# A change to a kernel

A Trainium2 kernel in Tile. Each change is traced through the code before it is run; then its result is given, and at the end why.

## The inputs

From the reference program:

~~~python
D_MODEL = 1024
BATCH = 1
SEQ = 256
DEPTH = 2
GRID_W = 64
CTX_LEN = 256
ATTN_HEAD_DIM = 64
ATTN_HEADS = 8
ATTN_KV_HEADS = 2
ATTN_Q_PER_KV = ATTN_HEADS // ATTN_KV_HEADS
ATTN_WIDTH = ATTN_HEADS * ATTN_HEAD_DIM
ATTN_KV_WIDTH = ATTN_KV_HEADS * ATTN_HEAD_DIM
Q_BLOCK = 128
ROPE_THETA = 10000.0
ROPE_AXIS_DIM = ATTN_HEAD_DIM // 2
GLA_HEADS = 4
GLA_DK = 64
GLA_DV = 128
GLA_K_WIDTH = GLA_HEADS * GLA_DK
GLA_V_WIDTH = GLA_HEADS * GLA_DV
GLA_GATE_RANK = 16
GLA_GATE_TEMP = 16.0
GLA_CHUNK = 64
SGU_GROUPS = 4
SGU_CHUNK = 128
SGU_WIDTH = 512
SGU_GROUP_DIM = SGU_WIDTH // SGU_GROUPS
DEEPNORM_ALPHA = (2 * DEPTH) ** 0.25
DEEPNORM_BETA = (8 * DEPTH) ** -0.25
EPS = 1e-6
SPLIT_SIZES = (
    ATTN_WIDTH, ATTN_KV_WIDTH, ATTN_KV_WIDTH, ATTN_WIDTH,
    GLA_K_WIDTH, GLA_K_WIDTH, GLA_V_WIDTH, GLA_GATE_RANK, GLA_GATE_RANK,
    GLA_V_WIDTH,
    SGU_WIDTH, SGU_WIDTH, SGU_WIDTH,
    D_MODEL, D_MODEL, D_MODEL,
)
PROJ_WIDTH = sum(SPLIT_SIZES)
DN_HEADS = 4
def setup_inputs(seed=0):
    out = dict(first_inputs(seed))
    for name, value in second_inputs(seed + 1).items():
        if name != "x":
            out[name + "_2"] = value
    return out
def setup_inputs(seed=0):
    import zlib
    import numpy as np
    out = dict(_drawn_inputs(seed))
    spreads = {}
    factors = {'ctx': 8.0,
     'c_ctx': 8.0,
     'b_ada': 8.0,
     'attn_q_norm': 8.0,
     'attn_k_norm': 8.0,
     'gla_a2_f': 8.0,
     'gla_ab_f': 8.0,
     'gla_a2_b': 8.0,
     'gla_ab_b': 8.0,
     'gla_o_norm': 64.0,
     'sgu_ln_g': 22.149,
     'sgu_ln_b': 45.73,
     'sgu_b': 42.216,
     'w_br_attn': 7.467,
     'cf_conv_b_2': 5.345,
     'cf_ln_w_2': 3.674,
     'cf_ln_b_2': 8.0,
     'gate_b_2': 8.0,
     'dn_norm_w_2': 3.077}
    for name, (base, spread) in spreads.items():
        noise = np.random.default_rng([zlib.crc32(name.encode()), seed]).standard_normal(out[name].shape)
        drawn = base * np.exp(spread * noise) if base else spread * noise
        out[name] = __import__('jax').numpy.asarray(drawn.astype(out[name].dtype))
    for name, factor in factors.items():
        out[name] = (out[name] * factor).astype(out[name].dtype)
    return out
~~~

## The kernel

This version passes the check below. Parts that the changes do not touch are left out, as marked.

~~~python
from contextlib import ExitStack, contextmanager, nullcontext
import numpy as np
import concourse.bass as bass
import concourse.tile as tile
from concourse import mybir
F32 = mybir.dt.float32
F32R = mybir.dt.float32r
I32 = mybir.dt.int32
U8 = mybir.dt.uint8
AF = mybir.ActivationFunctionType
ALU = mybir.AluOpType
AX = mybir.AxisListType
PSUM = bass.MemoryType.PSUM
P = 128
D = 1024
KT = 8
EPS = 1e-6
ALPHA = float(4.0 ** 0.25)
A_Q, A_K, A_V, A_G = 0, 512, 640, 768
G_Q, G_K, G_V, G_A, G_G = 1280, 1536, 1792, 2304, 2336
S_U, S_V, S_G = 2848, 3360, 3872
M_A, M_G, M_S = 4384, 5408, 6432
Q2, K2, V2, Z_A, AB2, CF_V, CF_G, Z_B, GT2 = 0, 512, 1024, 1536, 2048, 2064, 2576, 3088, 3600
def plan():
# ... lines 25 to 29 left out
        for part in range(3) if l else (2,):
            for k in range(8):
                keys.append(("ada", l, part, k))
    for l in range(2):
        def att():
            if l == 0:
                for kk in range(4):
                    keys.append(("mw", "w1", l, A_Q + 256, kk))
            for c0 in (A_K, A_Q, A_Q + 256) if l else (A_Q,):
                for kk in range(2):
                    keys.append(("mv", "w1", l, c0, kk))
        def sgu():
            for g in range(2):
                for kk in range(2):
                    keys.append(("mv", "w1", l, S_V + 256 * g, kk))
            for c0 in (S_U, S_G):
                for c in range(4):
                    keys.append(("st", "w1", l, c0 + 128 * c))
        def gla(g):
            keys.append(("st", "w1", l, G_K + 128 * g))
            for kk in range(2):
                keys.append(("mv", "w1", l, G_V + 256 * g, kk))
            keys.append(("st", "w1", l, G_Q + 128 * g))
        def gate(c0):
            for c in range(4):
                keys.append(("st", "w1", l, c0 + 128 * c))
        def branch(name, m0):
            for jj in range(4):
                keys.append(("br", name, l, jj))
                keys.append(("st", "w1", l, m0 + 256 * jj))
                keys.append(("st", "w1", l, m0 + 256 * jj + 128))
# ... lines 61 to 85 left out
PLAN = plan()
INDEX = {k: i for i, k in enumerate(PLAN)}
def ada_cols(part):
    return [2048 + 256 * q for q in range(4)] if part == 2 else [1024 * a + 512 * part + 256 * b for a in range(2) for b in range(2)]
def piece(key, mats):
    if key[0] == "aq":
        _, q, j = key
# ... lines 93 to 95 left out
        _, l, part, k = key
# ... lines 97 to 99 left out
        _, name, l, c0 = key
        return mats[name][l][:, c0:c0 + P].reshape(8, P, P).transpose(1, 0, 2).reshape(P, 1024)
    if key[0] == "mv":
        _, name, l, c0, kk = key
# ... lines 104 to 106 left out
        _, name, l, c0, kk = key
        w = mats[name][l][kk * 256:(kk + 1) * 256, c0:c0 + 512]
        return w.reshape(2, P, 512).transpose(1, 0, 2).reshape(P, 1024)
    _, name, l, jj = key
    w = mats[name][l][:, jj * 256:(jj + 1) * 256]
    return w.reshape(4, P, 2, P).transpose(1, 2, 0, 3).reshape(P, 1024)
COLS = {}
def _cols():
    at = 0
    def put(name, n):
        nonlocal at
        COLS[name] = (at, n)
        at += n
# ... lines 120 to 135 left out
NCOL = _cols()
HOLD = 1
PACES = [[4, 0, 12, 0], [6, 0, 12, 0]]
TL = 400
LATE = 3
PACE1 = 1
PACE2 = 1
TAPS = 5
SKIP = 4
PRE = 2
PREP = 3
class Builder:
    def __init__(self, nc, tc, io):
        self.nc, self.tc, self.io = nc, tc, io
        self.n = 0
        self.hold = {}
    def nm(self, s):
        self.n += 1
        return f"{s}_{self.n}"
    def t(self, pool, shape, dt=F32, tag=None, bufs=None):
        kw = {"tag": tag}
        if bufs is not None:
            kw["bufs"] = bufs
        return pool.tile(shape, dt, name=self.nm(tag), **kw)
    def big(self, shape, dt=F32, tag=None):
        if tag:
            return self.bigp.tile(shape, dt, name=self.nm(tag), tag=tag, bufs=1)
        return self.bigp.tile(shape, dt, name=self.nm("big"), tag="big")
    def ps(self, shape=(P, 512)):
        return self.psX.tile(list(shape), F32, name=self.nm("px"), tag="px")
    def psg(self, shape=(P, 512)):
        return self.psG.tile(list(shape), F32, name=self.nm("pg"), tag="pg")
    def pa(self):
        return self.psA.tile([P, 512], F32, name=self.nm("pa"), tag="pa")
    def split(self, h, l, src):
        self.nc.scalar.copy(h, src)
        self.nc.vector.tensor_tensor(l, src, h.bitcast(F32), ALU.subtract)
    def mm(self, out, lhsT, rhs, start, stop):
        self.last_mm = self.nc.tensor.matmul(out, lhsT, rhs, start=start, stop=stop).ins
    def mm3(self, out, lh, ll, rh, rl, start, stop):
        self.mm(out, lh, rh, start, False)
        self.mm(out, lh, rl, False, False)
        self.mm(out, ll, rh, False, stop)
    def tr(self, out, in_):
        k = in_.shape[0]
        self.nc.tensor.transpose(out, in_, self.ident[:k, :k])
    def urgent(self):
        return self.tc.high_priority(offset=3000)
    def raw(self, key, pool=None):
        raw = self.t(pool, [P, 1024], tag="araw", bufs=8) if pool else self.t(self.wpool, [P, 1024], tag="raw", bufs=3)
        self.nc.sync.dma_start(raw, self.io["W"][INDEX[key]])
        return raw
    def weight(self, key, pool=None, name="", calm=False):
        hold = self.hold.pop(key, ())
        with nullcontext(), self.behind(*hold):
            raw = self.raw(key)
        with self.urgent(), self.behind(*hold):
            h = self.t(pool or self.wpool, [P, 1024], F32R, tag="wh" + name)
            l = self.t(pool or self.wpool, [P, 1024], F32R, tag="wl" + name)
            self.split(h, l, raw)
        return h, l
# ... lines 197 to 214 left out
    def col(self, name):
        a, n = COLS[name]
        return self.cols[:, a:a + n]
    def gemm_st(self, key, t0, tn, width=P):
        h, l = self.weight(key)
        ps = self.psg()
        out = ps[:, :tn]
        for k in range(KT):
            self.mm3(out, h[:, k * P:(k + 1) * P], l[:, k * P:(k + 1) * P],
                     self.hTh[:, k, t0:t0 + tn], self.hTl[:, k, t0:t0 + tn], k == 0, k == KT - 1)
        return out
# ... lines 226 to 242 left out
    def gemm_part(self, kk, w, actT, banks):
        for k in range(2):
            rh, rl = (x[:, k * 512:(k + 1) * 512] for x in w)
            for i in range(4):
                sh, sl = (x[:, kk * 2 + k, i * P:(i + 1) * P] for x in actT)
                self.mm(banks[i], sh, rh, kk + k == 0, False)
                self.mm(banks[i], sl, rh, False, False)
                self.mm(banks[i], sh, rl, False, kk + k == 4)
                if k:
                    yield i, banks[i]
    def build(self):
        nc, tc, io = self.nc, self.tc, self.io
        self.filler = iter(())
        with tc.tile_pool(name="const", bufs=1) as cp, \
                tc.tile_pool(name="w", bufs=3) as wpool, \
                tc.tile_pool(name="small", bufs=4) as small, \
                tc.tile_pool(name="psG", bufs=2, space=PSUM) as psG, \
                tc.tile_pool(name="psA", bufs=1, space=PSUM) as self.psA, \
                tc.tile_pool(name="psX", bufs=5, space=PSUM) as psX:
            self.cp, self.wpool, self.small, self.psG, self.psX = cp, wpool, small, psG, psX
            first = cp.tile([P, 17], F32, name="first")
            nc.scalar.dma_start(first, io["first"])
            cc, self.upper = first[:, 0:16], first[:, 16:17]
            self.ident = cp.tile([P, P], F32, name="ident")
            nc.scalar.dma_start(self.ident, io["ident"])
            sg = cp.tile([P, 16], F32, name="csg")
            nc.scalar.activation(sg, cc, AF.Sigmoid)
            self.sc = cp.tile([P, 8, 32], F32, name="sc")
            nc.vector.memset(self.sc, 0.0)
            nc.vector.tensor_tensor(self.sc[:, :, 0:2], cc.rearrange("p (a b) -> p a b", b=2), sg.rearrange("p (a b) -> p a b", b=2), ALU.mult)
            con = cp.tile([P, 3 * P + 32], F32, name="con")
            self.con = con
            self.U1, self.L1, self.ones = (con[:, i * P:(i + 1) * P] for i in range(3))
            self.id32 = con[:, 3 * P:]
            self.maskc = cp.tile([P, 5, 2, 32], U8, name="maskc")
            self.mask = cp.tile([P, 5, 32], U8, name="mask")
            self.zero = cp.tile([P, 32], F32, name="zero")
            nc.vector.memset(self.zero, 0.0)
            self.cols = cp.tile([P, NCOL], F32, name="cols")
            self.rope = cp.tile([P, 2, 2, 64], F32, name="rope")
            self.eps = cp.tile([P, 1], F32, name="eps")
            nc.vector.memset(self.eps, EPS)
            self.one = cp.tile([P, 1], F32, name="one")
            nc.vector.memset(self.one, 1.0)
            self.inv512 = cp.tile([P, P], F32, name="inv512")
            nc.vector.memset(self.inv512, 1.0 / 512.0)
            with tc.tile_pool(name="act", bufs=1) as self.act, tc.tile_pool(name="big", bufs=3) as self.bigp:
                self.first_block()
            self.second_block()
            self.act2.release()
            self.xp.release()
    def first_block(self):
        self.hTh = self.t(self.act, [P, KT, 512], F32R, tag="hTh")
        self.hTl = self.t(self.act, [P, KT, 512], F32R, tag="hTl")
        self.paT = self.t(self.act, [33, 512], tag="paT")
        self.nc.vector.memset(self.paT[32:33, :], 1.0)
        with self.tc.tile_pool(name="start", bufs=1) as sp:
            self.start(sp)
        self.trunk(0)
        self.xp = self.tc.alloc_tile_pool(name="x2", bufs=1, side="right")
        self.x2 = [self.t(self.xp, [P, D], tag=f"x2{i}") for i in range(2)]
        self.trunk(1)
    def start(self, sp):
        nc, io = self.nc, self.io
        xT = self.t(sp, [P, KT, 512], tag="xT")
        mod = self.t(sp, [P, 2, 8, 2], tag="mod")
        rows = self.t(sp, [P, 4, P], tag="rows")
        nc.scalar.dma_start(rows, io["bq"])
        actT = self.hTh, self.hTl
        self.early = [self.ps() for _ in range(4)]
        pa, wa, w = self.ps(), None, None
        for q in range(4):
            ks = range(2 * q, 2 * q + 2)
            self.ada_quarter(sp, q, rows[:, q], mod)
            nc.sync.dma_start(xT[:, 2 * q:2 * q + 2], io["xT"][:, 2 * q:2 * q + 2])
            if q == 0:
                wa = self.decay_weights(sp, 0)
            else:
                for _ in self.gemm_part(q - 1, w, actT, self.early):
                    pass
                self.decay_part(pa, wa, 0, 512, range(2 * q - 2, 2 * q))
            if q < 3:
                w = self.weight(("mw", "w1", 0, A_Q + 256, q), calm=True)
            for k in ks:
                v = xT[:, k, 0:256]
                nc.vector.tensor_scalar(v, v, mod[:, 1, k, 1:2], mod[:, 0, k, 1:2], ALU.mult, ALU.add)
                v = xT[:, k, 256:512]
                nc.scalar.activation(v, v, AF.Identity, bias=mod[:, 0, k, 0:1], scale=mod[:, 1, k, 0:1])
                self.split(self.hTh[:, k, :], self.hTl[:, k, :], xT[:, k, :])
        nc.sync.dma_start(self.con, io["con"])
        nc.sync.dma_start(self.cols, io["cols"])
        nc.sync.dma_start(self.rope, io["rope"])
        for name, to in (("mask", self.mask), ("maskc", self.maskc)):
            m = self.t(sp, list(to.shape), tag=name)
            nc.sync.dma_start(m, io[name])
            nc.gpsimd.tensor_copy(to, m)
        self.decay_part(pa, wa, 0, 512, range(6, 8))
    def ada_quarter(self, pool, q, row, mod):
        nc = self.nc
        ps = self.pa()
        for j in range(4):
            raw = self.raw(("aq", q, j), pool)
            for k in (2 * j, 2 * j + 1):
                for g in range(4):
                    o = k % 2 * 512 + g * P
                    nc.tensor.matmul(ps[32 * g:32 * g + 32, :P], self.sc[:, k, :], raw[:, o:o + P],
                                     start=k == 0, stop=k == 7, tile_position=(0, 32 * g))
        nc.vector.scalar_tensor_tensor(row, ps[:, :P], self.upper, row, ALU.add, ALU.add)
        pt = self.psg()
        self.tr(pt[:, :P], row)
        nc.vector.tensor_copy(mod[:, :, 2 * q:2 * q + 2, :], pt[:, :P].rearrange("p (a c v) -> p a c v", a=2, c=2)[..., 0:2])
    def ada_part(self, pool, l, part, out):
        nc = self.nc
        row = self.t(pool, [P, 256], tag="arow")
        nc.scalar.dma_start(row, self.io["bada"][l, part])
        ps = self.pa()
        for k in range(8):
            raw = self.raw(("ada", l, part, k))
            for q in range(4):
                self.nc.tensor.matmul(ps[32 * q:32 * q + 32, :256], self.sc[:, k, :], raw[:, 256 * q:256 * (q + 1)],
                                      start=k == 0, stop=k == 7, tile_position=(0, 32 * q))
            if k < 7:
                yield
        if part == 2:
            nc.vector.tensor_tensor(row, ps[:, :256], row, ALU.add)
            for v in ((0, 1) if l == 0 else (0,)):
                for q2 in range(2):
                    pt = self.psg()
                    for b in range(2):
                        r = 32 * (2 * q2 + b) + v
                        self.mm(pt[:, b * 256:(b + 1) * 256], self.ident[:, r:r + 1].to_broadcast([P, P]), row, True, True)
                    nc.scalar.activation(out[v][:, q2 * 512:(q2 + 1) * 512], pt, AF.Copy, scale=0.5)
        else:
            nc.vector.scalar_tensor_tensor(row, ps[:, :256], self.upper, row, ALU.add, ALU.add)
            pt = self.psg()
            for c in range(2):
                self.tr(pt[:, c * P:(c + 1) * P], row[:, c * P:(c + 1) * P])
            for a in range(2):
                src = pt[:, :256].rearrange("p (c a b v) -> p a b c v", c=2, a=2, b=2)[:, a, :, :, 0:2]
                dst = out[:, a, 4 * part:4 * part + 4, :].rearrange("p (b c) v -> p b c v", b=2)
                nc.vector.tensor_copy(dst, src)
        yield
    def trunk(self, l):
        nc, tc, io = self.nc, self.tc, self.io
        self.T0, self.TN = (0, 512) if l == 0 else (256, 256)
        self.tiles = [0, 1, 2, 3] if l == 0 else [2, 3]
        TN = self.TN
        with tc.tile_pool(name=f"m{l}", bufs=1) as mp:
            self.mp = mp
            if l == 0:
                self.yraw_a = self.big([P, 4, TN], tag="ya")
                self.yraw_g = self.big([P, 4, TN], tag="yg")
                self.m = [self.big([P, 4, TN], tag=f"m{i}") for i in range(2)]
            else:
                m = self.big([P, 8, TN], tag="m0")
                self.m = [m[:, 0:4], m[:, 4:8]]
                y = self.big([P, 8, TN], tag="m1")
                self.yraw_a, self.yraw_g = y[:, 0:4], y[:, 4:8]
            self.decay = self.decay_inputs(l)
            next(self.decay, None)
            with tc.tile_pool(name=f"sgu{l}", bufs=1) as sp:
                self.attention(l)
                self.sgu(l, sp)
            if l == 0:
                self.filler = self.adaln(mp)
            units = self.units(l)
            pre0, rate0, mid, rate1 = PACES[l]
            for n, rate, hp in ((pre0, rate0, 0), (mid, rate1, 1)):
                for _ in range(int(n)):
                    next(units, None)
                due = 0.0
                for _ in self.gla(l, hp):
                    due += rate
                    while due >= 1:
                        due -= 1
                        next(units, None)
            for _ in units:
                pass
            self.fill(4)
            for _ in self.gate_y(l, G_G, self.yraw_g):
                pass
            with tc.tile_pool(name=f"late{l}", bufs=1, reuse_waits="tile") as lp:
                self.lp = lp
                self.mh = self.t(lp, [P, 8, TN], F32R, tag="mh")
                self.ml = self.t(lp, [P, 8, TN], F32R, tag="ml")
                for _ in self.branch(l, "bg", M_G, 2, tg=self.tg if l else None):
                    pass
                self.fill(32)
                self.out_ln(l)
    def units(self, l):
        yield from self.branch(l, "bs", M_S, 0)
        yield from self.gate_y(l, A_G, self.yraw_a)
        yield from self.branch(l, "ba", M_A, 1)
        if l:
            yield from self.gates(l, M_G, "tg")
    def sgu(self, l, sp):
        nc, tc, io = self.nc, self.tc, self.io
        T0, TN = self.T0, self.TN
        nt = len(self.tiles)
        wsT = self.t(sp, [P, 4, P], tag="wsT")
        nc.gpsimd.dma_start(wsT, io["sguw"][l])
        bs = self.t(sp, [P, 4, P], tag="bs")
        nc.gpsimd.dma_start(bs, io["sgub"][l])
        sv = self.big([P, nt, 512])
        for g in range(2):
            def evac(i, ps, g=g):
                nc.scalar.copy(sv[:, self.tiles.index(i), g * 256:(g + 1) * 256], ps)
            self.gemm_mv([("mv", "w1", l, S_V + 256 * g, kk) for kk in range(2)], (self.hTh, self.hTl), self.tiles, evac)
        mv = self.t(sp, [P, nt, 2], tag="mv")
        for i in range(nt):
            st = self.t(self.small, [P, 6], tag="st")
            nc.vector.bn_stats(st, sv[:, i, :])
            nc.vector.bn_aggr(mv[:, i, :], st)
        ve = self.t(sp, [P, nt], tag="ve")
        nc.vector.tensor_scalar(ve, mv[:, :, 1], EPS, None, ALU.add)
        rs = self.t(sp, [P, nt], tag="rs")
        self.rstd(self.small, rs, ve, nt)
        for i in range(nt):
            nc.vector.tensor_scalar(sv[:, i, :], sv[:, i, :], mv[:, i, 0:1], rs[:, i:i + 1], ALU.subtract, ALU.mult)
        su = self.big([P, 4, TN])
        for c in range(4):
            ps = self.gemm_st(("st", "w1", l, S_U + P * c), T0, TN)
            with self.urgent():
                nc.scalar.activation(su[:, c, :], ps, AF.Copy, scale=0.5)
        pr = self.psg()
        self.mm(pr, self.ones, wsT.rearrange("p a b -> p (a b)"), True, True)
        gcol, bcol = self.col(("sgug", l)), self.col(("sgub", l))
        for g in range(4):
            base = bs[:, g, :]
            nc.vector.scalar_tensor_tensor(base, pr[:, g * P:(g + 1) * P], bcol[:, g:g + 1], base, ALU.mult, ALU.add)
        for g in range(4):
            pm = self.psg()
            for i in range(nt):
                self.mm(pm[:, i * P:(i + 1) * P], sv[:, i, g * P:(g + 1) * P], wsT[:, g, :], True, True)
            mix = self.t(sp, [P, nt, P], tag="mix")
            nc.vector.scalar_tensor_tensor(mix, pm[:, :TN].rearrange("p (a b) -> p a b", b=P), gcol[:, g:g + 1],
                                           bs[:, g:g + 1, :].to_broadcast([P, nt, P]), ALU.mult, ALU.add)
            nc.vector.tensor_tensor(su[:, g, :], su[:, g, :], mix.rearrange("p a b -> p (a b)"), ALU.mult)
        for _ in self.gate_y(l, S_G, su):
            pass
    def gate_y(self, l, c0, y):
        nc = self.nc
        self.yh = self.big([P, 4, self.TN], F32R)
        self.yl = self.big([P, 4, self.TN], F32R)
        for c in range(4):
            self.fill()
            ps = self.gemm_st(("st", "w1", l, c0 + P * c), self.T0, self.TN)
            sl = self.t(self.mp, [P, self.TN], tag="th", bufs=3)
            with self.urgent():
                nc.scalar.activation(sl, ps, AF.Tanh, scale=0.5)
                nc.vector.scalar_tensor_tensor(sl, sl, 1.0, ps, ALU.add, ALU.mult)
            with self.urgent():
                nc.vector.tensor_tensor(sl, sl, y[:, c, :], ALU.mult)
                self.split(self.yh[:, c, :], self.yl[:, c, :], sl)
            yield
    def gates(self, l, m0, tag):
        tg = self.tg = self.t(self.mp, [P, 8, self.TN], tag=tag)
        for j in range(8):
            self.fill()
            pg = self.gemm_st(("st", "w1", l, m0 + P * j), self.T0, self.TN)
            with self.urgent():
                self.nc.scalar.activation(tg[:, j], pg, AF.Tanh, scale=0.5)
            yield
    def branch(self, l, name, m0, which, part=range(4), tg=None):
        nc = self.nc
        TN = self.TN
        for jj in part:
            wh, wl = self.weight(("br", name, l, jj))
            for j2 in range(2):
                j = jj * 2 + j2
                self.fill()
                if tg is None:
                    pg = self.gemm_st(("st", "w1", l, m0 + P * j), self.T0, TN)
                    th = self.t(self.mp, [P, TN], tag="th", bufs=3)
                    with self.urgent():
                        nc.scalar.activation(th, pg, AF.Tanh, scale=0.5)
                else:
                    th = tg[:, j]
                pb = self.psg()[:, :TN]
                for k in range(4):
                    o = (j2 * 4 + k) * P
                    self.mm3(pb, wh[:, o:o + P], wl[:, o:o + P], self.yh[:, k, :], self.yl[:, k, :], k == 0, k == 3)
                m_ = self.m[j // 4][:, j % 4, :]
                with self.urgent():
                    if which == 0:
                        nc.vector.scalar_tensor_tensor(m_, th, 1.0, pb, ALU.add, ALU.mult)
                    else:
                        nc.vector.scalar_tensor_tensor(th, th, 1.0, pb, ALU.add, ALU.mult)
                        nc.vector.tensor_tensor(m_, m_, th, ALU.add)
                if which == 2:
                    with self.urgent():
                        self.split(self.mh[:, j, :], self.ml[:, j, :], m_)
                yield
    def attention(self, l):
        nc, tc, io = self.nc, self.tc, self.io
        T0, TN = self.T0, self.TN
        with tc.tile_pool(name=f"att{l}", bufs=1, reuse_waits="tile") as ap:
# ... lines 540 to 561 left out
            def evac(i, ps):
                nc.scalar.copy(kv[i], ps)
# ... lines 564 to 579 left out
                def evac(i, ps, g=g):
                    nc.scalar.copy(qkv[i][:, g * 256:(g + 1) * 256], ps)
# ... lines 582 to 675 left out
    def decay_weights(self, pool, l):
        raw = self.t(self.wpool, [P, 256], tag="raw", bufs=3)
        (self.nc.gpsimd if l else self.nc.sync).dma_start(raw, self.io["wga"][l])
        wah = self.t(pool, [P, 256], F32R, tag="wh")
        wal = self.t(pool, [P, 256], F32R, tag="wl")
        self.split(wah, wal, raw)
        return wah, wal
    def decay_part(self, pa, wa, a, n, ks):
        for k in ks:
            self.mm3(pa[0:32, :n], wa[0][:, k * 32:(k + 1) * 32], wa[1][:, k * 32:(k + 1) * 32],
                     self.hTh[:, k, a:a + n], self.hTl[:, k, a:a + n], k == 0, k == KT - 1)
        if KT - 1 in ks:
            with self.urgent():
                self.nc.scalar.copy(self.paT[0:32, a:a + n], pa[0:32, :n])
    def decay_inputs(self, l):
        self.halves = [(0, 512)] if l == 0 else [(0, 256), (256, 256)]
        if l == 0:
            return
        wa = self.decay_weights(self.wpool, l)
        for (a, n) in self.halves:
            self.decay_part(self.psg(), wa, a, n, range(KT))
            yield
    def gla(self, l, hp):
        nc, tc, io = self.nc, self.tc, self.io
        T0, TN = self.T0, self.TN
        nt = len(self.tiles)
        with tc.tile_pool(name=f"gla{l}{hp}", bufs=1, reuse_waits="tile") as gp:
# ... lines 703 to 716 left out
            def evac(i, ps):
                nc.scalar.copy(v[:, i, :], ps)
# ... lines 719 to 753 left out
            S = self.t(gp, [P, 4, 2, P], tag="S")
# ... lines 755 to 794 left out
            for n, i in enumerate(self.tiles):
# ... lines 796 to 803 left out
                def blocks(out, x, y):
                    for a in range(2):
                        for b in range(4):
                            o = slice(32 * b, 32 * b + 32)
                            nc.tensor.matmul(out[o, a, :], x[:, a, o], y[:, a, o], start=True, stop=True, tile_position=(0, 32 * b))
                blocks(pc[:, 5], kv, qv)
                for levs in (range(0, 4), range(4, 7)):
                    nl = len(levs)
                    e = self.t(gp, [P, nl, 2, P], tag="e", bufs=2)
                    for li, lev in enumerate(levs):
                        B = 1 << lev
# ... lines 815 to 822 left out
                    for li, lev in enumerate(levs):
                        if lev < 5:
                            B = 1 << lev
# ... lines 826 to 829 left out
                    for li, lev in enumerate(levs):
# ... lines 831 to 833 left out
                        B = 1 << lev
                        for a in range(2):
                            for m in range(P // (2 * B)):
                                for d in range(2):
                                    s0, t0 = 2 * B * m + B * d, 2 * B * m + B * (1 - d)
                                    ch, ks, ts = slice(64 * d, 64 * d + 64), slice(s0, s0 + B), slice(t0, t0 + B)
                                    nc.tensor.matmul(pa[ks, a, ts], e[ch, li, a, ks], qe[ch, li, a, ts], start=True, stop=True,
                                                     tile_position=(64 * d, s0))
                    if levs[0] == 0:
                        nc.vector.tensor_copy(blk, pc[:, 5])
                    for lev in levs:
                        if lev < 5:
                            nc.vector.copy_predicated(blk, self.mask[:, lev, None, :].to_broadcast([P, 2, 32]), pc[:, lev])
                for a in range(2):
                    for b in range(4):
                        o = slice(32 * b, 32 * b + 32)
                        nc.tensor.matmul(pa[o, a, o], self.zero, self.zero, start=True, stop=True, tile_position=(0, 32 * b))
                nc.scalar.copy(att, pa)
                ec = self.t(gp, [P, 2, P], tag="ec")
# ... lines 853 to 855 left out
                for h in range(2):
# ... lines 857 to 859 left out
                    for b in range(4):
                        r = slice(32 * b, 32 * b + 32)
                        nc.tensor.matmul(o[r], blk[r, h, :], v[r, i, h * P:(h + 1) * P], start=False, stop=True, tile_position=(32 * b, 32 * b))
                nc.scalar.copy(oraw[:, n].rearrange("p a b -> p (a b)"), po[:, :256])
                sq = self.t(gp, [P, 2, P], tag="sq")
# ... lines 865 to 868 left out
            nc.vector.tensor_scalar(ssf, ssf, 1.0 / 128.0, EPS, ALU.mult, ALU.add)
            rs = self.t(gp, [P, 2 * nt], tag="rs")
            self.rstd(self.small, rs, ssf, 2 * nt)
            of = oraw.rearrange("p n h t -> p (n h) t")
            nc.vector.tensor_tensor(of, of, rs[:, :, None].to_broadcast([P, 2 * nt, P]), ALU.mult)
            for n2 in range(nt // 2):
                pt = self.ps()
                for h in range(2):
                    for n in range(2):
                        self.tr(pt[:, (h * 2 + n) * P:(h * 2 + n + 1) * P], oraw[:, 2 * n2 + n, h, :])
                nc.scalar.activation(self.yraw_g[:, 2 * hp:2 * hp + 2, n2 * 256:(n2 + 1) * 256],
                                     pt.rearrange("p (a b) -> p a b", a=2), AF.Copy, scale=onorm)
    def adaln(self, pool):
        nc, tc, io = self.nc, self.tc, self.io
        self.mod1 = self.t(self.cp, [P, 2, 8, 2], tag="mod1")
        yield from self.ada_part(pool, 1, 0, self.mod1)
        yield from self.ada_part(pool, 1, 1, self.mod1)
        self.g0 = self.big([P, 2, D])
        yield from self.ada_part(pool, 0, 2, [self.g0[:, 0], self.g0[:, 1]])
        self.g1 = self.big([P, D], tag="ya")
        yield from self.ada_part(pool, 1, 2, [self.g1])
    def fill(self, n=1):
        for _ in range(n):
            next(self.filler, None)
    def out_ln(self, l):
        nc, tc, io = self.nc, self.tc, self.io
        lp = self.lp
        T0 = self.T0
        pgb = self.big([P, 2, D], tag="m1" if l else None)
        nc.gpsimd.dma_start(pgb[:, 0], io["postg"][l])
        nc.gpsimd.dma_start(pgb[:, 1], io["postb"][l])
        keys = [[("mv", "wo", l, 256 * g, kk) for kk in range(2)] for g in range(4)]
        if l == 0:
            rx = [self.big([P, 2, D], tag=t) for t in ("m0", "yg")]
            r = {i: rx[i // 2][:, i % 2] for i in range(4)}
            for i in range(4):
                nc.gpsimd.dma_start(r[i], io["xtok"][i])
            self.res = [r[2], r[3]]
            G = self.t(lp, [P, 8, 2], tag="G")
            nc.vector.tensor_tensor(G, self.mod1[:, 1], self.col("pg")[:, :, None].to_broadcast([P, 8, 2]), ALU.mult)
            B = self.t(lp, [P, 8, 2], tag="B")
            nc.vector.tensor_tensor(B, self.mod1[:, 1], self.col("pb")[:, :, None].to_broadcast([P, 8, 2]), ALU.mult)
            nc.vector.tensor_tensor(B, B, self.mod1[:, 0], ALU.add)
        else:
            r = {2: self.res[0], 3: self.res[1]}
            wh = [self.t(self.act, [P, 4, 1024], F32R, tag=t) for t in ("hTh", "hTl")]
            wb = [self.big([P, 2, 1024], F32R) for _ in range(2)]
            for j, key in enumerate(keys[0] + keys[1] + keys[2]):
                h, l_ = [x[:, j] for x in wh] if j < 4 else [x[:, j - 4] for x in wb]
                with self.urgent():
                    self.split(h, l_, self.raw(key))
                keys[j // 2][j % 2] = (h, l_)
            keys[3] = [self.weight(k) for k in keys[3]]
            self.norm_row(lp, 0)
            self.act2 = tc.alloc_tile_pool(name="act2", bufs=1, side="right", reuse_waits="tile")
# ... lines 924 to 928 left out
        def work(i, g, w):
            def evac(i, ps):
                sl = slice(g * 256, (g + 1) * 256)
                t_ = self.t(lp, [P, 256], tag="ot", bufs=2)
                nc.vector.tensor_tensor(t_, ps, self.g0[:, 1 - i // 2, sl], ALU.mult)
                nc.vector.scalar_tensor_tensor(r[i][:, sl], r[i][:, sl], ALPHA, t_, ALU.mult, ALU.add)
                nc.vector.bn_stats(st[i][:, g, :], r[i][:, sl])
            self.gemm_mv(w, (self.mh, self.ml), [i], evac)
        def norm(i):
            mv = self.t(self.small, [P, 2], tag="mv")
            nc.vector.bn_aggr(mv, st[i])
            rs = self.root(mv[:, 1:2])
            for b in range(2):
                n = r[i][:, b * 512:(b + 1) * 512]
                nc.vector.tensor_scalar(n, n, mv[:, 0:1], rs, ALU.subtract, ALU.mult)
# ... lines 944 to 964 left out
        mm = self.last_mm
# ... lines 966 to 980 left out
                def evac(_, ps):
                    sl = slice(g * 256, (g + 1) * 256)
                    t_ = self.t(lp, [P, 256], tag="ot", bufs=2)
                    nc.vector.tensor_tensor(t_, ps, self.g1[:, sl], ALU.mult)
                    nc.vector.scalar_tensor_tensor(r[i][:, sl], r[i][:, sl], ALPHA, t_, ALU.mult, ALU.add)
                    nc.vector.bn_stats(st[:, g, :], r[i][:, sl])
# ... lines 987 to 1026 left out
    def second_block(self):
        nc, tc, io = self.nc, self.tc, self.io
        for l in range(2):
            self.hybrid(l)
    def new_hidden(self):
        self.hTh = self.t(self.act2, [P, KT, 256], F32R, tag="hTh")
        self.hTl = self.t(self.act2, [P, KT, 256], F32R, tag="hTl")
    def square(self, pool, ss, i, g, n=256):
        sq = self.t(pool, [P, n], mybir.dt.bfloat16, tag="rsq")
        self.nc.scalar.activation(sq, self.res[i][:, n * g:n * (g + 1)], AF.Square, accum_out=ss[:, g:g + 1])
    def rms_col(self, ss):
        sm = self.t(self.small, [P, 1], tag="rsm")
        self.nc.vector.tensor_reduce(sm, ss, AX.X, ALU.add)
        return self.root(sm, 1.0 / D)
    def root(self, x, f=1.0):
        nc = self.nc
        y, xh, b, rs = (self.t(self.small, [P, 1], tag=t) for t in ("rry", "rrx", "rrb", "rrs"))
        nc.scalar.activation(y, x, AF.Sqrt, bias=self.eps, scale=f)
        nc.vector.tensor_scalar(xh, x, -0.5 * f, -0.5 * EPS, ALU.mult, ALU.add)
        nc.vector.reciprocal(y, y)
        nc.vector.scalar_tensor_tensor(b, y, xh, y, ALU.mult, ALU.mult)
        nc.vector.scalar_tensor_tensor(rs, b, 1.5, y, ALU.add, ALU.mult)
        return rs
    def gate_weights(self, l):
        wab = self.t(self.act2, [P, 128], tag="wab")
        self.nc.gpsimd.dma_start(wab, self.io["wab"][l])
        self.wab = [self.t(self.act2, [P, 128], F32R, tag=t) for t in ("wabh", "wabl")]
        self.split(*self.wab, wab)
    def norm_row(self, pool, l):
        self.nwrow = self.t(pool, [P, D], tag="nwrow")
        self.nc.gpsimd.dma_start(self.nwrow, self.io["nwrow"][l])
    def weigh(self, xs, i, sl, engine=None):
        (engine or self.nc.vector).tensor_tensor(xs[:, sl], self.res[i][:, sl], self.nwrow[:, sl], ALU.mult)
    def next_rows(self, xs, ss, last):
        rs = self.rms_col(ss)
        for b in range(2):
            v = xs[:, b * 512:(b + 1) * 512]
            if last and b == 0:
                self.dve = self.nc.vector.tensor_scalar(v, v, rs, None, ALU.mult).ins
            else:
                self.nc.scalar.activation(v, v, AF.Copy, scale=rs)
        return xs
    def next_hidden(self, i, xs):
        return self.low_parts(i, self.high_parts(i, xs))
    def high_parts(self, i, xs):
        pts = []
        for b in range(2):
            pt = self.ps()
            for c in range(4):
                o = b * 512 + c * P
                self.tr(pt[:, c * P:(c + 1) * P], xs[:, o:o + P])
            pts.append(pt.rearrange("p (c t) -> p c t", t=P))
            self.last_act = self.nc.scalar.copy(self.hTh[:, b * 4:b * 4 + 4, i * P:(i + 1) * P], pts[b]).ins
        return pts
    def low_parts(self, i, pts):
        for b in range(2):
            at = slice(b * 4, b * 4 + 4), slice(i * P, (i + 1) * P)
            dve = self.nc.vector.tensor_tensor(self.hTl[:, *at], pts[b], self.hTh[:, *at].bitcast(F32), ALU.subtract).ins
        return self.last_act, dve
    @contextmanager
    def behind(self, *ins):
        with ExitStack() as es:
            for x in ins:
                es.enter_context(self.tc.issue_after(x))
            yield
    def hold_weights(self, l, ins):
        for c in range(HOLD, 4):
            self.hold["st", "w2", l, K2 + P * c] = ins
    def output(self, xs, i, ss):
        self.next_rows(xs, ss, i)
        for b in range(2):
            sl = slice(b * 512, (b + 1) * 512)
            (self.nc.sync, self.nc.scalar)[b].dma_start(self.io["out"][i][:, sl], xs[:, sl])
    def hybrid(self, l):
        nc, tc, io = self.nc, self.tc, self.io
        self.T0, self.TN = 0, 256
        T = 256
        with tc.tile_pool(name=f"hy{l}", bufs=1) as hp:
# ... lines 1105 to 1112 left out
            with tc.tile_pool(name=f"cf{l}", bufs=1, reuse_waits="tile") as fp:
                def cf(pool, qT, vt):
                    return self.conformer(l, fp, za, tg, hb, pool, qT, vt, ybh, ybl), self.conv31(l, fp, ybh, ybl)
                with tc.tile_pool(name=f"dn{l}", bufs=1, reuse_waits="tile") as dp:
                    self.delta(l, dp, za, yah, yal, cf)
                    self.fill(64)
            mp = self.tc.alloc_tile_pool(name=f"mo{l}", bufs=1, reuse_waits="tile")
# ... lines 1120 to 1151 left out
                    def evac(i, ps):
                        x = self.res[i][:, g * 256:(g + 1) * 256]
                        nc.vector.scalar_tensor_tensor(x, ps, 0.5, x, ALU.mult, ALU.add)
                        self.square(mp, ss, i, g)
                        self.weigh(rows, i, slice(g * 256, (g + 1) * 256))
# ... lines 1157 to 1169 left out
    def delta(self, l, dp, za, yah, yal, cf):
        nc, tc, io = self.nc, self.tc, self.io
        T = 256
# ... lines 1173 to 1178 left out
        pt = self.ps()
# ... lines 1180 to 1190 left out
        nc.scalar.activation(e1, e1, AF.Exp, scale=-1.0)
        beta = self.t(dp, [P, 2, 8], tag="beta")
        nc.scalar.activation(beta, b_, AF.Tanh, scale=0.5)
# ... lines 1194 to 1222 left out
        with tc.tile_pool(name=f"ch{l}", bufs=2, reuse_waits="tile") as hp:
# ... lines 1224 to 1265 left out
    def qkv(self, l, pool, base, o, c, out):
        nc = self.nc
        T = 256
        w5 = self.col(("qkvw", l))
        ps = self.gemm_st(("st", "w2", l, base + P * c), 0, T)
# ... lines 1271 to 1283 left out
        for hp in range(2):
# ... lines 1285 to 1294 left out
    def lockstep(self, gens, pace):
        live, due, rnd = list(gens), 0.0, 0
        while live:
            for x in list(live):
                if next(x, self) is self:
                    live.remove(x)
                due += (pace if rnd > 2 else PREP) / len(gens)
                self.fill(int(due))
                due -= int(due)
                next(self.side, None)
            rnd += 1
    def delta_pair(self, hp, i, gs, beta, nb, kT, qT, kt, vt, kk, part):
# ... lines 1307 to 1309 left out
        def new(tag):
            return self.t(hp, [P, 2, 4, P], tag=tag)
        def four(x):
            return x.rearrange("p (a b) -> p a b", a=4)
        def bc(x):
            return x[:, :, None].to_broadcast([P, 4, P])
# ... lines 1316 to 1331 left out
        nc.scalar.activation(x, x, AF.Exp, scale=-1.0)
        yield
        A = new("A")
# ... lines 1335 to 1341 left out
        def comp(tag):
            return self.t(hp, [P, 2, 4, 32], tag=tag)
        def quad(b):
            return slice(32 * b, 32 * b + 32)
# ... lines 1346 to 1351 left out
        W = part["W"] = new("W")
# ... lines 1353 to 1381 left out
        U = self.t(hp, [P, 4, 32], tag="U")
# ... lines 1383 to 1405 left out
        U = self.t(hp, [P, 4, 64], tag="U")
# ... lines 1407 to 1420 left out
        ps = self.ps()
# ... lines 1422 to 1428 left out
        yield
    def delta_chain(self, hp, dr, gs, kT, parts):
        nc = self.nc
        eg = gs[2]
        def flat(x):
            return x.rearrange("p a b -> p (a b)")
# ... lines 1435 to 1469 left out
    def conformer(self, l, fp, za, tg, hb, pool, qT, vt, ybh, ybl):
        nc, tc, io = self.nc, self.tc, self.io
        T = 256
# ... lines 1473 to 1514 left out
        for _ in self.side:
# ... lines 1516 to 1527 left out
    def conv31(self, l, fp, ybh, ybl):
        nc = self.nc
        T = 256
        for _ in range(SKIP):
# ... lines 1532 to 1560 left out
        nc.scalar.activation(rs, rs, AF.Exp, scale=-0.5)
# ... lines 1562 to 1570 left out
def lay_out(inp):
# ... lines 1572 to 1574 left out
    W = np.empty((len(PLAN), P, 1024), np.float32)
    for i, k in enumerate(PLAN):
        W[i] = piece(k, mats)
# ... lines 1578 to 1582 left out
    for part in range(3):
# ... lines 1584 to 1593 left out
    def put(name, v):
        at, n = COLS[name]
        cols[:, at:at + n] = v
# ... lines 1597 to 1633 left out
    a["con"] = np.concatenate([le, le.T, np.ones((P, P), np.float32), np.tile(np.eye(32, dtype=np.float32), (4, 1))], axis=1)
# ... lines 1635 to 1652 left out
def kernel(**inputs):
# ... lines 1654 to 1657 left out
    io = {}
    for name, v in arrays.items():
        io[name] = nc.dram_tensor(f"in_{name}", v.shape, mybir.dt.from_np(v.dtype), kind="ExternalInput").ap()
    out = nc.dram_tensor("out_y", (256, D), F32, kind="ExternalOutput").ap()
# ... lines 1662 to 1667 left out
~~~

## The check

Each version is built for the chip and then run in the instruction-level simulator with its race detector on. The run must end, and the outputs must be finite and agree with the reference within bounds. A version can fail by a data race, a semaphore race, a deadlock, NaN or inf, wrong values, a read of memory that it has not written, or a refusal by the build. The simulator fills memory that was never written with NaN and refuses most reads of bytes that still belong to an earlier tile. Tile gives a tile its slot at its first write; tiles of one tag take their slots in the order in which the code first writes them, while other ready work may be reordered; a deadlock over slots is found when the kernel is built.

## Change 1, to the kernel above

~~~diff
--- before.py
+++ after.py
@@ -276,8 +276,10 @@
             self.id32 = con[:, 3 * P:]
             self.maskc = cp.tile([P, 5, 2, 32], U8, name="maskc")
             self.mask = cp.tile([P, 5, 32], U8, name="mask")
-            self.zero = cp.tile([P, 32], F32, name="zero")
-            nc.vector.memset(self.zero, 0.0)
+            self.pick = cp.tile([P, 34], F32, name="pick")
+            nc.vector.memset(self.pick, 0.0)
+            nc.vector.memset(self.pick[:, 1:2], 1.0)
+            self.zero = self.pick[:, 2:34]
             self.cols = cp.tile([P, NCOL], F32, name="cols")
             self.rope = cp.tile([P, 2, 2, 64], F32, name="rope")
             self.eps = cp.tile([P, 1], F32, name="eps")
@@ -335,7 +337,7 @@
         for name, to in (("mask", self.mask), ("maskc", self.maskc)):
             m = self.t(sp, list(to.shape), tag=name)
             nc.sync.dma_start(m, io[name])
-            nc.gpsimd.tensor_copy(to, m)
+            self.pool_start = nc.gpsimd.tensor_copy(to, m).ins
         self.decay_part(pa, wa, 0, 512, range(6, 8))
     def ada_quarter(self, pool, q, row, mod):
         nc = self.nc
@@ -351,37 +353,49 @@
         pt = self.psg()
         self.tr(pt[:, :P], row)
         nc.vector.tensor_copy(mod[:, :, 2 * q:2 * q + 2, :], pt[:, :P].rearrange("p (a c v) -> p a c v", a=2, c=2)[..., 0:2])
-    def ada_part(self, pool, l, part, out):
+    def ada_sums(self, raws, acc, l, part):
         nc = self.nc
-        row = self.t(pool, [P, 256], tag="arow")
+        vs = (0,) if (l, part) == (1, 2) else (0, 1)
+        for k in range(8):
+            raw = self.t(raws, [P, 1024], tag="adaw")
+            nc.gpsimd.dma_start(raw, self.io["W"][INDEX["ada", l, part, k]])
+            for v in vs:
+                sc = self.sc[:, k, v:v + 1]
+                if k == 0:
+                    nc.gpsimd.tensor_scalar(acc[:, v], raw, sc, None, ALU.mult)
+                else:
+                    nc.gpsimd.scalar_tensor_tensor(acc[:, v], raw, sc, acc[:, v], ALU.mult, ALU.add)
+        return vs
+    def ada_row(self, pool, acc, vs, l, part, tag):
+        nc = self.nc
+        row = self.t(pool, [P, 256], tag=tag)
         nc.scalar.dma_start(row, self.io["bada"][l, part])
         ps = self.pa()
-        for k in range(8):
-            raw = self.raw(("ada", l, part, k))
+        for v in vs:
             for q in range(4):
-                self.nc.tensor.matmul(ps[32 * q:32 * q + 32, :256], self.sc[:, k, :], raw[:, 256 * q:256 * (q + 1)],
-                                      start=k == 0, stop=k == 7, tile_position=(0, 32 * q))
-            if k < 7:
-                yield
+                nc.tensor.matmul(ps[32 * q:32 * q + 32, :256], self.pick[:, 1 - v:33 - v], acc[:, v, 256 * q:256 * (q + 1)],
+                                 start=v == 0, stop=v == vs[-1], tile_position=(0, 32 * q))
         if part == 2:
             nc.vector.tensor_tensor(row, ps[:, :256], row, ALU.add)
-            for v in ((0, 1) if l == 0 else (0,)):
-                for q2 in range(2):
-                    pt = self.psg()
-                    for b in range(2):
-                        r = 32 * (2 * q2 + b) + v
-                        self.mm(pt[:, b * 256:(b + 1) * 256], self.ident[:, r:r + 1].to_broadcast([P, P]), row, True, True)
-                    nc.scalar.activation(out[v][:, q2 * 512:(q2 + 1) * 512], pt, AF.Copy, scale=0.5)
         else:
             nc.vector.scalar_tensor_tensor(row, ps[:, :256], self.upper, row, ALU.add, ALU.add)
-            pt = self.psg()
-            for c in range(2):
-                self.tr(pt[:, c * P:(c + 1) * P], row[:, c * P:(c + 1) * P])
-            for a in range(2):
-                src = pt[:, :256].rearrange("p (c a b v) -> p a b c v", c=2, a=2, b=2)[:, a, :, :, 0:2]
-                dst = out[:, a, 4 * part:4 * part + 4, :].rearrange("p (b c) v -> p b c v", b=2)
-                nc.vector.tensor_copy(dst, src)
-        yield
+        return row, ps[:, 256:512]
+    def ada_cols(self, row, pt, part, out):
+        nc = self.nc
+        for c in range(2):
+            self.tr(pt[:, c * P:(c + 1) * P], row[:, c * P:(c + 1) * P])
+        for a in range(2):
+            src = pt[:, :256].rearrange("p (c a b v) -> p a b c v", c=2, a=2, b=2)[:, a, :, :, 0:2]
+            dst = out[:, a, 4 * part:4 * part + 4, :].rearrange("p (b c) v -> p b c v", b=2)
+            nc.vector.tensor_copy(dst, src)
+    def ada_gate(self, row, out):
+        for v, o in enumerate(out):
+            for q2 in range(2):
+                pt = self.psg()
+                for b in range(2):
+                    r = 32 * (2 * q2 + b) + v
+                    self.mm(pt[:, b * 256:(b + 1) * 256], self.ident[:, r:r + 1].to_broadcast([P, P]), row, True, True)
+                self.nc.scalar.activation(o[:, q2 * 512:(q2 + 1) * 512], pt, AF.Copy, scale=0.5)
     def trunk(self, l):
         nc, tc, io = self.nc, self.tc, self.io
         self.T0, self.TN = (0, 512) if l == 0 else (256, 256)
@@ -391,8 +405,6 @@
             self.mp = mp
             if l == 0:
                 self.yraw_a = self.big([P, 4, TN], tag="ya")
-                self.yraw_g = self.big([P, 4, TN], tag="yg")
-                self.m = [self.big([P, 4, TN], tag=f"m{i}") for i in range(2)]
             else:
                 m = self.big([P, 8, TN], tag="m0")
                 self.m = [m[:, 0:4], m[:, 4:8]]
@@ -400,11 +412,17 @@
                 self.yraw_a, self.yraw_g = y[:, 0:4], y[:, 4:8]
             self.decay = self.decay_inputs(l)
             next(self.decay, None)
-            with tc.tile_pool(name=f"sgu{l}", bufs=1) as sp:
-                self.attention(l)
-                self.sgu(l, sp)
+            with nullcontext() if l else tc.tile_pool(name="ada", bufs=2, reuse_waits="tile") as raws:
+                ada = iter(()) if l else self.adaln(mp, raws)
+                next(ada, None)
+                with tc.tile_pool(name=f"sgu{l}", bufs=1) as sp:
+                    self.attention(l)
+                    self.sgu(l, sp)
+                for _ in ada:
+                    pass
             if l == 0:
-                self.filler = self.adaln(mp)
+                self.yraw_g = self.big([P, 4, TN], tag="yg")
+                self.m = [self.big([P, 4, TN], tag=f"m{i}") for i in range(2)]
             units = self.units(l)
             pre0, rate0, mid, rate1 = PACES[l]
             for n, rate, hp in ((pre0, rate0, 0), (mid, rate1, 1)):
@@ -418,7 +436,11 @@
                         next(units, None)
             for _ in units:
                 pass
-            self.fill(4)
+            if l == 0:
+                self.g0 = self.big([P, 2, D])
+                self.ada_gate(self.grows[0], [self.g0[:, 0], self.g0[:, 1]])
+                self.g1 = self.big([P, D], tag="ya")
+                self.ada_gate(self.grows[1], [self.g1])
             for _ in self.gate_y(l, G_G, self.yraw_g):
                 pass
             with tc.tile_pool(name=f"late{l}", bufs=1, reuse_waits="tile") as lp:
@@ -427,7 +449,6 @@
                 self.ml = self.t(lp, [P, 8, TN], F32R, tag="ml")
                 for _ in self.branch(l, "bg", M_G, 2, tg=self.tg if l else None):
                     pass
-                self.fill(32)
                 self.out_ln(l)
     def units(self, l):
         yield from self.branch(l, "bs", M_S, 0)
@@ -474,7 +495,7 @@
             pm = self.psg()
             for i in range(nt):
                 self.mm(pm[:, i * P:(i + 1) * P], sv[:, i, g * P:(g + 1) * P], wsT[:, g, :], True, True)
-            mix = self.t(sp, [P, nt, P], tag="mix")
+            mix = self.t(self.mp, [P, TN], tag="th", bufs=3).rearrange("p (a b) -> p a b", b=P)
             nc.vector.scalar_tensor_tensor(mix, pm[:, :TN].rearrange("p (a b) -> p a b", b=P), gcol[:, g:g + 1],
                                            bs[:, g:g + 1, :].to_broadcast([P, nt, P]), ALU.mult, ALU.add)
             nc.vector.tensor_tensor(su[:, g, :], su[:, g, :], mix.rearrange("p a b -> p (a b)"), ALU.mult)
@@ -878,15 +899,20 @@
                         self.tr(pt[:, (h * 2 + n) * P:(h * 2 + n + 1) * P], oraw[:, 2 * n2 + n, h, :])
                 nc.scalar.activation(self.yraw_g[:, 2 * hp:2 * hp + 2, n2 * 256:(n2 + 1) * 256],
                                      pt.rearrange("p (a b) -> p a b", a=2), AF.Copy, scale=onorm)
-    def adaln(self, pool):
-        nc, tc, io = self.nc, self.tc, self.io
+    def adaln(self, pool, raws):
+        nc = self.nc
         self.mod1 = self.t(self.cp, [P, 2, 8, 2], tag="mod1")
-        yield from self.ada_part(pool, 1, 0, self.mod1)
-        yield from self.ada_part(pool, 1, 1, self.mod1)
-        self.g0 = self.big([P, 2, D])
-        yield from self.ada_part(pool, 0, 2, [self.g0[:, 0], self.g0[:, 1]])
-        self.g1 = self.big([P, D], tag="ya")
-        yield from self.ada_part(pool, 1, 2, [self.g1])
+        parts = ((1, 0, "m0"), (1, 1, "m1"), (0, 2, "yg"), (1, 2, None))
+        sums = []
+        for l, part, tag in parts:
+            acc = self.big([P, 2, 1024], tag=tag) if tag else self.t(raws, [P, 1, 1024], tag="acc", bufs=1)
+            with self.behind(self.pool_start):
+                sums.append((acc, self.ada_sums(raws, acc, l, part)))
+        yield
+        with self.behind(self.last_mm):
+            for n in range(2):
+                self.ada_cols(*self.ada_row(pool, *sums[n], *parts[n][:2], f"arow{n}"), n, self.mod1)
+            self.grows = [self.ada_row(pool, *sums[n], *parts[n][:2], f"arow{n % 2}")[0] for n in (2, 3)]
     def fill(self, n=1):
         for _ in range(n):
             next(self.filler, None)
~~~

### Trace

1. The diff, hunk by hunk.
 - `build`: `zero` becomes `pick` [P,34] in `cp`; `zero` is now columns 2:34.
 - `start`: keeps the last mask copy as `pool_start`.
 - `ada_part` is split into `ada_sums` (GpSimd, tag `adaw`), `ada_row` (bank `pa`), `ada_cols` and `ada_gate` (bank `pg`).
 - `trunk`: a pool `ada` surrounds attention and sgu at l=0. `yraw_g` and `m` are created afterwards, `g0` and `g1` after the units, and the `fill(4)` and `fill(32)` calls go.
 - `sgu`: `mix` moves to tag `th` in `mp`.
 - `adaln`: new accumulators in tags m0, m1, yg and `acc`; rows `arow0` and `arow1`.

2. `pick`. The first memset writes all 34 columns and the second writes column 1. Both are VectorE and overlap, so Tile tracks a write-after-write. For v=0, `self.pick[:, 1 - v:33 - v]` is columns 1:33, with its one at index 0. For v=1 it is columns 0:32, with its one at index 1. Both are 32 wide and inside 34. `zero` = 2:34 holds 32 columns of 0.0, so the gla zero blocks keep their shape and value. The start offsets of 0, 4 and 8 bytes are element-aligned.

3. Is the arithmetic the same? Before, row 32q+v of the bank was the sum over k and p of `sc[p,k,v]*raw_k[p,256q+j]`. Now acc[p,v,c] starts at k=0 with `tensor_scalar` MULT, gains raw*sc at k=1, 4 and 7, and the matmul with a column of ones sums p. For v=0 every other output row receives zero; for v=1 row 1 receives the sum and row 0 gains zero. Rows 2 to 31 are zero, as they were when `sc` was memset beyond column 1. Part (1,2) uses only v=0, and `ada_gate` reads only r=32*(...)+0 for `[self.g1]`. Nothing needs its row 1.

4. Accumulation flags. The order is v outer, q inner: (0,q0..q3) with start=True, then (1,q0..q3) with start=False, stop=True. Each q owns one 32-partition quadrant. The Trainium skill's PSUM page has the first-matmul flag clear bits over the bank in the written quadrants only, so q1's start leaves q0 alone. Each v=1 matmul therefore finds its bits set and adds. For vs=(0,), start and stop are both true.

5. The shared bank: `return row, ps[:, 256:512]`. Could the transposes overlap VectorE's read of `ps[:, :256]`? `self.tr(..., row[...])` reads `row`, which that VectorE instruction produces, so the transpose waits for it. The bits cleared by a transpose belong to a finished group. The next `self.pa()` has bufs=1 and waits for the two VectorE copies out of `pt`. For n=2 and 3 the half is simply unused. No open group and no concurrent pair remains.

6. GpSimd operands. `raw`, `acc` and `sc[:, k, v:v+1]` are all fp32 in SBUF, with no PSUM operand. The scalar is [P,1]. In place, acc is read and written at the same addresses, on the same partitions, hence by the same core. The skill's warning about consecutive Pool instructions concerns partitions written by a different core. The load through GpSimd's queue has equal dtypes and 128 partitions. The skill does not list `scalar_tensor_tensor` for Pool by name; its list of common operations is not exclusive, so a small build risk stays.

7. Slots of `adaw`, bufs=2: k=0 takes slot 0, k=1 slot 1, and k=2 needs the two readers of k=0, which stand earlier on Pool and depend only on k=0's load and `sc`. The same holds at part 2, k=3, and at the last k=7 (one reader for v=0). The edge behind `pool_start` points backwards, to a copy traced in `start`. No cycle arises.

8. Accumulator slots. m0, m1 and yg are 2*1024*4 = 8192 bytes; the l=0 tiles [P,4,512] are 8192 too. The holders are first written in `adaln`, last read by `ada_row`'s matmuls, and only then do `branch` and `gla` write `m` and `yraw_g`, traced later. Does anything between need those tags? Printed sgu uses only default `big`. Attention's body is partly left out; whether it borrows one of the tags cannot be read.

9. The generator. `next(ada, None)` stops at `yield` with the first `behind` already closed. After sgu the loop resumes under `behind(self.last_mm)`; `last_mm` is then a matmul of sgu's `gate_y`, so the edges again point backwards. `nullcontext() if l else tc.tile_pool(...)` parses as one context expression, and l=1 uses an empty iterator. `acc` in `raws` is last read by row n=3, inside the `ada` pool.

10. Arguments. `ada_row(pool, *sums[n], *parts[n][:2], tag)` gives acc, vs, l, part, tag. `ada_cols(*..., n, self.mod1)` gives row, pt, part, out with n=0,1 matching parts (1,0) and (1,1). The method does not collide with the module function `ada_cols`, since it is reached through `self`. INDEX keys `"ada", l, part, k` are the same tuples as before.

11. Rows. `arow0` serves n=0 and n=2, `arow1` n=1 and n=3, in `mp` with bufs=1. The n=2 DMA waits on the transposes of n=0, traced earlier. The last pair lives until `ada_gate`, with no later writer of those tags in printed code.

12. `g0`, `g1` and `big`. `big` has three slots. `g0` comes after yh and yl of A_G, and takes the slot freed by an older y tile. The next yh and yl wait for the finished "ba" branch. At out_ln, `pgb` waits for one of those after "bg". No holder waits for a later one. `g1` takes tag ya after `yraw_a`'s last read in `gate_y(l, A_G, ...)`, within the units. `mod1` is written before out_ln reads it.

13. The removed fills. The old filler produced `mod1`, `g0` and `g1`; each now has its own writer before the first read. `self.filler` stays `iter(())` in the trunks, so `fill()` does nothing.

14. `mix`: [P,TN] viewed as [P,nt,128], 4*128=512 or 2*128=256. `th` has three slots; g=3 waits for g=0's product, an earlier VectorE read. The later `sl` tiles follow in code order.

15. Space. The `ada` pool adds 2*4096+4096 = 12288 bytes while attention and sgu are open; `mix` gives back 2048 and the extra row costs 1024. Attention's tiles are left out, so the total cannot be formed.

16. Weighing. No printed line yields a race, a wrong value or an unwritten read. What remains is space, a hidden tag user in attention, and the Pool form. The riskiest new access is the reuse of m0, m1 and yg by accumulators; it is closed because `branch` and `gla` first write `m` and `yraw_g` in code traced after `ada_row`'s matmuls, the accumulators' last readers. The forecast is a pass, with a build refusal as the likeliest alternative.

Verdict before the run: it passes the check (chance of passing: 77 in 100).

### Result

The version was refused by the build.

~~~text
ValueError: I-480: Engine Pool is invalid for TensorScalarPtr instruction. Must be DVE. A scalar_tensor_tensor runs only on the Vector engine (DVE), and the compiler refuses the program. Use nc.vector.scalar_tensor_tensor
  line 303, in first_block: self.trunk(0)
  line 417, in trunk: next(ada, None)
  line 910, in adaln: sums.append((acc, self.ada_sums(raws, acc, l, part)))
  line 367, in ada_sums: nc.gpsimd.scalar_tensor_tensor(acc[:, v], raw, sc, acc[:, v], ALU.mult, ALU.add)
~~~

## Why change 1 failed

Another version passed the same check. Against the failing version (the hunks that bear on the fault; 2 others are left out):

~~~diff
--- before.py
+++ after.py
@@ -357,14 +357,17 @@
         nc = self.nc
         vs = (0,) if (l, part) == (1, 2) else (0, 1)
         for k in range(8):
-            raw = self.t(raws, [P, 1024], tag="adaw")
-            nc.gpsimd.dma_start(raw, self.io["W"][INDEX["ada", l, part, k]])
-            for v in vs:
-                sc = self.sc[:, k, v:v + 1]
-                if k == 0:
-                    nc.gpsimd.tensor_scalar(acc[:, v], raw, sc, None, ALU.mult)
-                else:
-                    nc.gpsimd.scalar_tensor_tensor(acc[:, v], raw, sc, acc[:, v], ALU.mult, ALU.add)
+            for c in range(0, 1024, 512):
+                raw = self.t(raws, [P, 512], tag="adaw", bufs=3)
+                nc.gpsimd.dma_start(raw, self.io["W"][INDEX["ada", l, part, k]][:, c:c + 512])
+                for v in vs:
+                    sc, to = self.sc[:, k, v:v + 1], acc[:, v, c:c + 512]
+                    if k == 0:
+                        nc.gpsimd.tensor_scalar(to, raw, sc, None, ALU.mult)
+                        continue
+                    pr = raw if v == vs[-1] else self.t(raws, [P, 512], tag="adap", bufs=1)
+                    nc.gpsimd.tensor_scalar(pr, raw, sc, None, ALU.mult)
+                    nc.gpsimd.tensor_tensor(to, to, pr, ALU.add)
         return vs
     def ada_row(self, pool, acc, vs, l, part, tag):
         nc = self.nc
~~~

The refused line is `nc.gpsimd.scalar_tensor_tensor(acc[:, v], raw, sc, acc[:, v], ALU.mult, ALU.add)` in `ada_sums`. It is reached through `next(ada, None)` in `trunk` at l=0. At k=0 the branch takes `nc.gpsimd.tensor_scalar`, and no refusal names that line. The first `scalar_tensor_tensor` comes at k=1, v=0 of part (1, 0), and the reported frames fit it.

The rule comes from the message: the instruction, named there `TensorScalarPtr`, is invalid on engine Pool and "Must be DVE". It concerns the engine; shapes, dtypes and addresses play no part in it.

The printed hunk of the repair removes the call. Each step becomes `nc.gpsimd.tensor_scalar(pr, raw, sc, None, ALU.mult)` followed by `nc.gpsimd.tensor_tensor(to, to, pr, ALU.add)`. The same sum is formed from two instructions that Pool accepts, so this cures the fault. For v=0 of two the product goes to the tag `adap`, because `raw` is still needed; for the last v it overwrites `raw`. The hunk also loads and sums each weight tile in halves of 512 columns, which has no bearing on the refusal. The two other hunks are not printed.

On a chip. The build refuses this version, so no program exists and nothing reaches a chip.

The trace in hindsight. Step 6 met the right line and let it through. It checked dtype, memory space and core ownership, then wrote that the list of common operations "is not exclusive, so a small build risk stays". That assumed an elementwise form offered by one engine is offered by another. The printed code gave a hint only: every `scalar_tensor_tensor` in the printed kernel is issued on `nc.vector`, and GpSimd computes only `tensor_copy` there. The Trainium skill's GPSIMD page names `memset`, `tensor_copy`, `tensor_tensor`, `tensor_reduce` and `iota`, never this fused form; its Vector engine page lists `scalar_tensor_tensor` in a check on two-input Vector instructions. The rule itself is printed nowhere before the message.

Step 16 ranked a build refusal second but named the reuse of m0, m1 and yg as the riskiest access, when the new Pool opcode was riskier.

Two smaller slips had no bearing on the result. Step 1 reads as if `ada_cols` used the bank `pg`, but its `pt` is `ps[:, 256:512]` of the `pa` bank, as step 5 says. Step 3 has acc gain raw*sc at k=1, 4 and 7, but the code adds it at every k from 1 to 7.

To carry over. When a change moves arithmetic to GpSimd, check each opcode against that engine as well as its operands: `scalar_tensor_tensor` with a [P,1] scalar runs only on the Vector engine, while `tensor_scalar` and `tensor_tensor` built on Pool here.
